# A change to a kernel

A Trainium2 kernel in raw Bass. Each change is traced through the code before it is run; then its result is given, and at the end why.

## The inputs

From the reference program:

~~~python
D_MODEL = 1024
BATCH = 1
SEQ = 256
DEPTH = 2
N_MIXERS = 4
ROPE_THETA = 500000.0
NORM_EPS = 1e-6
QBLK = 128
NEG_INF = -1e30
POS_BIG = 1e30
D_FF = ((-(-8 * D_MODEL // 3) + 255) // 256) * 256
NSA_HEAD_DIM = 64
NSA_HEADS = D_MODEL // NSA_HEAD_DIM
NSA_KV_HEADS = 4
CMP_LEN = 32
CMP_STRIDE = 16
CMP_HIDDEN = 4 * NSA_HEAD_DIM
SEL_LEN = 64
SEL_TOP = 16
NSA_WIN = 512
MLA_HEADS = 16
MLA_NOPE = 64
MLA_ROPE = 32
MLA_V = 64
MLA_Q_LORA = 768
MLA_KV_LORA = 256
SWA_HEADS = 16
SWA_KV_HEADS = 2
SWA_HEAD_DIM = 64
SWA_WIN = 128
DIFF_HEAD_DIM = 64
DIFF_HEADS = D_MODEL // (2 * DIFF_HEAD_DIM)
kernel_name = "hybrid_nsa_mla_swa_diff_interleaved"
~~~

The reference program's inputs, by name, type and shape:

~~~text
x: float32 [1, 256, 1024]
positions: int32 [1, 256]
ln_mix_pre: float32 [2, 1024]
ln_mix_post: float32 [2, 1024]
ln_ffn_pre: float32 [2, 1024]
ln_ffn_post: float32 [2, 1024]
ffn_w_gate: float32 [2, 1024, 2816]
ffn_w_up: float32 [2, 1024, 2816]
ffn_w_down: float32 [2, 2816, 1024]
nsa_w_in: float32 [1, 1024, 2608]
nsa_cmp_pe_k: float32 [1, 32, 64]
nsa_cmp_w1_k: float32 [1, 2048, 256]
nsa_cmp_w2_k: float32 [1, 256, 64]
nsa_cmp_pe_v: float32 [1, 32, 64]
nsa_cmp_w1_v: float32 [1, 2048, 256]
nsa_cmp_w2_v: float32 [1, 256, 64]
nsa_w_out: float32 [1, 1024, 1024]
mla_w_in: float32 [1, 1024, 1056]
mla_q_norm: float32 [1, 768]
mla_kv_norm: float32 [1, 256]
mla_w_q_up: float32 [1, 768, 1536]
mla_w_kv_up: float32 [1, 256, 2048]
mla_w_out: float32 [1, 1024, 1024]
swa_w_in: float32 [0, 1024, 1280]
swa_sinks: float32 [0, 16]
swa_w_out: float32 [0, 1024, 1024]
diff_w_in: float32 [0, 1024, 3072]
diff_lam_q1: float32 [0, 64]
diff_lam_k1: float32 [0, 64]
diff_lam_q2: float32 [0, 64]
diff_lam_k2: float32 [0, 64]
diff_subln: float32 [0, 128]
diff_w_out: float32 [0, 1024, 1024]
~~~

## The kernel

This version passes the check below. Parts that the changes do not touch are left out, as marked.

~~~python
import math
from contextlib import ExitStack
import concourse.bass as bass
from concourse import mybir
from concourse.alu_op_type import AluOpType as ALU
F32 = mybir.dt.float32
F32R = mybir.dt.float32r
I32 = mybir.dt.int32
ACT = mybir.ActivationFunctionType
AX = mybir.AxisListType
P = 128
SEQ, D, F = 256, 1024, 2816
T = SEQ // P
KC = D // P
EPS = 1e-6
NEG = -1e30
HD = 64
HEADS = 16
QUAD = 4
TURNS = HEADS // QUAD
UNITS = T * QUAD
KVW = 256
CMP_STRIDE, CMP_LEN = 16, 32
NCMP = SEQ // CMP_STRIDE - 1
CROWS = QUAD * NCMP
CK = CMP_LEN * HD // P
GATES = 3 * HEADS
NOPE, ROPE = 64, 32
DK = NOPE + ROPE
QLAT, KVLAT = 768, 256
QC, KVC = QLAT // P, KVLAT // P
FB = 256
STEPS = F // FB
SLOT = 2048
NSA_LINKS, MLA_LINKS = 29, 15
SEL_SCALE = HD ** -0.5
MLA_SCALE = DK ** -0.5
TWO_PI = 2 * math.pi
ROUND = 1.5 * 2.0 ** 23
def two_pi_parts():
    parts, rest = [], TWO_PI
    for _ in range(3):
        unit = 2.0 ** (math.floor(math.log2(rest)) - 7)
        part = math.floor(rest / unit) * unit
# ... lines 45 to 55 left out
MLA_IN = FFN0 + 3 * STEPS
# ... lines 57 to 61 left out
class Tally:
    def __init__(self, eng, sem):
        self.eng, self.sem, self.n, self.turn, self.per = eng, sem, 0, None, 0
    def link(self, ins):
        ins.then_inc(self.sem, 1)
        self.n += 1
        self.eng.wait_ge(self.sem, self.n if self.turn is None else self.turn * self.per + self.n)
    def enter(self, turn, per):
        self.turn, self.per, self.at = turn, per, self.n
# ... lines 71 to 73 left out
def trunk(nc, x, positions, inv_freq, gains, lat_gain, nsa_w_in, pe_k, pe_v, w1_k, w1_v, w2_k, w2_v, nsa_w_out,
          mla_w_in, w_q_up, w_kv_up, mla_w_out, w_gate_up, w_down, out):
    with ExitStack() as ctx:
        def sb(name, shape, dt=F32):
            return ctx.enter_context(nc.sbuf_tensor(name, shape, dt))
        sems = {}
        def sem(name):
            if name not in sems:
                sems[name] = ctx.enter_context(nc.semaphore(name))
            return sems[name]
        raw = [sb(f"raw{i}", [P, SLOT]) for i in range(3)]
        w_hi = [sb(f"w_hi{i}", [P, SLOT], F32R) for i in range(3)]
        w_lo = [sb(f"w_lo{i}", [P, SLOT], F32R) for i in range(3)]
        act_hi = sb("act_hi", [P, KC, SEQ], F32R)
        act_lo = sb("act_lo", [P, KC, SEQ], F32R)
        h = sb("h", [P, T, D])
        u = sb("u", [P, T, D])
        gain = sb("gain", [P, 4, D])
        stats = sb("stats", [P, 64])
        ident = sb("ident", [P, P])
        mask = sb("mask", [P, SEQ])
# ... lines 95 to 98 left out
        eps = sb("eps", [P, 1])
        warm = sb("warm", [P, 1])
        hidT_hi = sb("hidT_hi", [P, 2, SEQ], F32R)
        hidT_lo = sb("hidT_lo", [P, 2, SEQ], F32R)
        qs = sb("qs", [P, T, QUAD * DK])
        qT = sb("qT", [P, QUAD, SEQ])
        s_sb = sb("s_sb", [P, 2, 512])
        pT = sb("pT", [P, 2, 512])
        silu = pT[:, 0, :].rearrange("p (t n) -> p t n", t=T)
        hid = pT[:, 1, :].rearrange("p (t n) -> p t n", t=T)
        smax = sb("smax", [P, 2, 2])
        nmax = sb("nmax", [P, 2, 2])
        waited = sb("waited", [P, 1])
        rsum = sb("rsum", [P, T, QUAD, 3])
# ... lines 113 to 130 stand in the diff
        c2T = [a.rearrange("p (g s) -> p g s", g=4) for a in (kc2_, vc2_)]
        blkf = blkf_
        w2 = w2_.rearrange("p (v c n) -> p v c n", v=2, c=2)
        vbd = vbd_.rearrange("p (g n) -> p g n", g=TURNS)
        cs = cs_.rearrange("p (t n) -> p t n", t=T)
        hidc = hidc_.rearrange("p (v n) -> p v n", v=2)
        hidcT = hidcT_[:, 0:2 * CROWS].rearrange("p (c n) -> p c n", c=2)
        hidcT_rep = hidcT_[:, 2 * CROWS:].rearrange("p (c g i n) -> p c g i n", c=2, g=TURNS, i=QUAD)
        kcs, kcT, cT = small_[:, 0:64], small_[:, 64:124], small_[:, 128:256]
# ... lines 140 to 151 stand in the diff
        mv = mv_.rearrange("p (t n) -> p t n", t=T)
        pos_i = sb("pos_i", [P, T + 1], I32)
# ... lines 154 to 160 stand in the diff
        loaded = [sem(f"slot{i}_loaded") for i in range(3)]
        hi_ready, lo_ready, weights_used = sem("hi_ready"), sem("lo_ready"), sem("weights_used")
        def at(n, turn, more):
            return n + more if turn is None else turn * 3 + (n + more)
        def split_hi(act, n, width, turn=None):
            s = n % 3
            act.wait_ge(loaded[s], 16 * (n // 3 + 1) if turn is None else turn * 16 + 16 * (n // 3 + 1))
            if n >= 3:
                act.wait_ge(weights_used, at(n, turn, -2))
            act.activation(w_hi[s][:, 0:width], raw[s][:, 0:width], ACT.Copy).then_inc(hi_ready, 1)
        def split_lo(dve, n, width, turn=None):
            s = n % 3
            dve.wait_ge(hi_ready, at(n, turn, 1))
            dve.tensor_tensor(w_lo[s][:, 0:width], raw[s][:, 0:width], w_hi[s][:, 0:width].bitcast(F32),
                              ALU.subtract).then_inc(lo_ready, 1)
# ... lines 176 to 180 left out
        def take(pe, n, turn=None):
            pe.wait_ge(lo_ready, at(n, turn, 1))
        def product(pe, dst, a_hi, a_lo, b_hi, b_lo, start, stop):
            pe.matmul(dst, a_lo, b_hi, start=start, stop=False)
            pe.matmul(dst, a_hi, b_lo, start=False, stop=False)
            return pe.matmul(dst, a_hi, b_hi, start=False, stop=stop)
        def project(pe, n, dst, chunks, width, first=0, total=KC, base=0, ts=range(T), done=True):
            s = n % 3
            for c in range(chunks):
                for t in ts:
                    tok = slice(t * P, (t + 1) * P)
                    k = first + c
                    last = product(pe, dst[t], act_hi[:, base + k, tok], act_lo[:, base + k, tok],
                                   w_hi[s][:, c * width:(c + 1) * width], w_lo[s][:, c * width:(c + 1) * width],
                                   k == 0, k == total - 1)
            if done:
                last.then_inc(weights_used, 1)
            return last
        def project_wide(pe, n, stat_hi, stat_lo, first, start, stop, last_of=None):
            s = n % 3
            for t in range(T):
                for c in range(2):
                    for half in range(2):
                        lo = c * D + half * 512
# ... lines 205 to 209 left out
            last.then_inc(weights_used, 1)
        def wait_used(eng, n, turn=None):
            eng.wait_ge(weights_used, at(n, turn, 1))
# ... lines 213 to 215 left out
        squares = s_sb[:, 0, :]
        def root(tally, s, t, k, name):
            act = tally.eng
            tally.link(act.activation(stat(s, t, k + 2), stat(s, t, k), ACT.Copy, scale=1.0 / D, bias=EPS))
            act.activation(stat(s, t, k + 3), stat(s, t, k + 1), ACT.Sqrt, scale=1.0 / D,
                           bias=stat(s, t, k + 2)).then_inc(sem(f"{name}{s}"), 1)
        def pre_root(tally, s, t):
            act = tally.eng
            for half in range(2):
# ... lines 225 to 228 left out
                tally.link(act.activation(squares, h[:, t, half * 512:(half + 1) * 512], ACT.Square,
                                          accum_out=stat(s, t, half)))
            root(tally, s, t, 0, "pre_root")
        def post_root(tally, s, t, n):
# ... lines 233 to 237 left out
            for half in range(2):
# ... lines 239 to 243 left out
                ins = act.activation(squares, bank[4 + 2 * t + half][:], ACT.Square, accum_out=stat(s, t, 4 + half))
                if t == 0 and half == 0:
                    ins.then_inc(sem(f"half_squared{s}"), 1)
                    act.wait_ge(sem(f"half_squared{s}"), 1)
                else:
                    tally.link(ins)
# ... lines 250 to 255 left out
        def gained(dve, s, t, n):
# ... lines 257 to 259 left out
                wait_used(dve, n)
            g = (2 * s + 1) % 4
            wait_gain(dve, 2 * s + 1)
            for half in ((1, 0) if t == 0 else (0, 1)):
                if t == 0 and half == 0:
                    dve.wait_ge(sem(f"half_squared{s}"), 1)
                cols = slice(half * 512, (half + 1) * 512)
                dve.tensor_tensor(u[:, t, cols], bank[4 + 2 * t + half][:], gain[:, g, cols],
# ... lines 268 to 274 stand in the diff
            inverted[0] += 1
            tally.link(dve.tensor_scalar(mean, total, 1.0 / width, rest, ALU.mult, ALU.add))
# ... lines 277 to 283 stand in the diff
            invert(tally, stat(s, t, 7), stat(s, t, 5), D, stat(s, t, 6))
            dve.wait_ge(sem(f"gained{s}"), 2 * t + 2)
            for half in range(2):
                cols = slice(half * 512, (half + 1) * 512)
                dve.scalar_tensor_tensor(h[:, t, cols], u[:, t, cols], stat(s, t, 7), h[:, t, cols],
                                         ALU.mult, ALU.add).then_inc(sem(f"h_ready{s}"), 1)
        def pre_norm(tally, s, t):
            dve = tally.eng
            dve.wait_ge(sem(f"pre_root{s}"), t + 1)
            invert(tally, stat(s, t, 3), stat(s, t, 1), D, stat(s, t, 2))
            wait_gain(dve, 2 * s)
            for half in range(2):
                cols = slice(half * 512, (half + 1) * 512)
                dve.scalar_tensor_tensor(u[:, t, cols], h[:, t, cols], stat(s, t, 3), gain[:, 2 * s % 4, cols],
                                         ALU.mult, ALU.mult).then_inc(sem(f"u_ready{s}"), 1)
        def warm_root(act):
            act.activation(warm[:], eps[:], ACT.Sqrt)
        def boundary_act(tally, s, n):
# ... lines 302 to 305 left out
            turn_act(tally.eng, f"u{s + 1}", 0)
            pre_root(tally, s + 1, 1)
            turn_act(tally.eng, f"u{s + 1}", 1)
        def boundary_dve(tally, s, n):
# ... lines 310 to 314 left out
            turn_dve(tally.eng, f"u{s + 1}", 0)
            pre_norm(tally, s + 1, 1)
            turn_dve(tally.eng, f"u{s + 1}", 1)
        def turn_pe(pe, name, src, t, halves=range(2), ready=None):
            for b in halves:
                if ready is not None:
                    pe.wait_ge(sem(ready), 2 * t + b + 1)
                for c in range(4):
                    k = 4 * b + c
                    last = pe.transpose(bank[2 * t + b][:, c * P:(c + 1) * P], src(t, k), ident[:])
                last.then_inc(sem(f"{name}_turned"), 1)
        def act_part(a, t, b):
            return a[:, 4 * b:4 * b + 4, t * P:(t + 1) * P]
        def turn_act(act, name, t):
            for b in range(2):
                act.wait_ge(sem(f"{name}_turned"), 2 * t + b + 1)
                act.activation(act_part(act_hi, t, b), bank[2 * t + b][:].rearrange("p (c n) -> p c n", c=4),
                               ACT.Copy).then_inc(sem(f"{name}_hi"), 1)
        def turn_dve(dve, name, t):
            for b in range(2):
# ... lines 335 to 344 stand in the diff
            for m in shape:
                n *= m
            def tmp(k):
                rows_ = view.shape[0]
                a = rope_tmp[0:rows_, k, 0:n]
                if len(shape) == 3:
                    return a.rearrange("p (a b c) -> p a b c", a=shape[0], b=shape[1])
                if len(shape) == 2:
                    return a.rearrange("p (a b) -> p a b", a=shape[0])
                return a
            x1, x2 = view[..., 0:half], view[..., half:2 * half]
            tally.link(dve.tensor_tensor(tmp(0), x1, c, ALU.mult))
            tally.link(dve.tensor_tensor(tmp(1), x2, s, ALU.mult))
            tally.link(dve.tensor_tensor(tmp(2), x2, c, ALU.mult))
            tally.link(dve.tensor_tensor(tmp(3), x1, s, ALU.mult))
            tally.link(dve.tensor_tensor(x1, tmp(0), tmp(1), ALU.subtract))
            ins = dve.tensor_tensor(x2, tmp(2), tmp(3), ALU.add)
            if last_sem is None:
                tally.link(ins)
            else:
                ins.then_inc(last_sem, 1)
# ... lines 366 to 370 left out
        def _(sp):
            def load(n, src, turn=None):
                s = n % 3
                if n >= 3:
                    sp.wait_ge(lo_ready, at(n, turn, -2))
                chunks, width = src.shape[1], src.shape[2]
                dst = raw[s][:, 0:chunks * width].rearrange("p (c n) -> p c n", c=chunks)
                sp.dma_start(dst, src).then_inc(loaded[s], 16)
# ... lines 379 to 393 left out
            sp.dma_start(gain[:, 0, :], gains[0:1, :].to_broadcast([P, D])).then_inc(sem("first_gain_loaded"), 16)
# ... lines 395 to 432 left out
        def _(pool):
            pool.memset(eps[:], EPS).then_inc(sem("eps"), 1)
            pool.dma_start(pos_i[:], positions).then_inc(sem("pos_loaded"), 16)
            pool.dma_start(invf[:], inv_freq.to_broadcast([P, 16])).then_inc(sem("pos_loaded"), 16)
            pool.memset(ident[:], 0.0).then_inc(sem("ident0"), 1)
            pool.wait_ge(sem("ident0"), 1)
            pool.affine_select(out=ident[:], in_=ident[:], compare_op=ALU.not_equal, fill=1.0, base=0,
                               pattern=[[-1, P]], channel_multiplier=1).then_inc(sem("ident"), 1)
# ... lines 441 to 454 left out
            for t in range(T):
                base = t * P - (CMP_LEN - 1)
# ... lines 457 to 471 left out
            for i, used in enumerate(("u_ready0", "h_ready0", "u_ready1", "h_ready1")):
# ... lines 473 to 476 left out
                if i == 1:
                    pool.dma_start(lat_g[:], lat_gain.to_broadcast([P, D])).then_inc(sem("lat_gain_loaded"), 16)
            split_lo_on_pool(pool, FFN1 + 1)
        @block.tensor
        def _(pe):
            def project_rows(n, dst, chunks, width, total=KC, base=0, firsts=None):
                for t in range(T):
                    first = 0
                    for k, c in enumerate(chunks):
                        if t == 0:
                            take(pe, n + k)
                        last = project(pe, n + k, dst, c, width, first, total, base, [t], done=False)
                        first += c
                last.then_inc(weights_used, len(chunks))
                return last
# ... lines 492 to 517 left out
            def first_block(s, n):
# ... lines 519 to 522 left out
                for t in range(T):
                    for k in range(KC):
# ... lines 525 to 530 left out
                        i, c, tok = (n + k // 4) % 3, k % 4, slice(t * P, (t + 1) * P)
# ... lines 532 to 534 left out
                        if t == 1 and c == 3:
                            last.then_inc(weights_used, 1)
                    if t == 0:
                        turn_half(1, 1)
            def attend(m, turn, fill, opening=False):
# ... lines 540 to 581 left out
                def cmp_turn(t):
                    pe.transpose(bank[5][0:CROWS, 64:64 + P], cs[:, t, 0:CROWS], ident[:]).then_inc(sem("cmp_turned"), 1)
# ... lines 584 to 624 left out
            def wait_queries(m, turn):
                pe.wait_ge(sem(f"{m}_roped"), turn + 1)
                if m == "mla":
                    pe.wait_ge(sem("mla_kv_out"), (turn + 1) * 2 * T)
# ... lines 629 to 641 left out
            pe.wait_ge(sem("ident"), 1)
# ... lines 643 to 649 left out
            for v in range(2):
                for t in range(T):
                    for g in range(4):
                        src = kvc[:, t, (v * 4 + g) * 2 * HD:(v * 4 + g + 1) * 2 * HD]
# ... lines 654 to 658 left out
            pe.wait_ge(sem("blk_lo"), 1)
            pe.wait_ge(sem("c2T_v"), 2)
            def compress(v, n, dst):
                for half in range(2):
# ... lines 663 to 668 left out
                    last.then_inc(weights_used, 1)
# ... lines 670 to 672 left out
            for b in range(2):
                for t in range(T):
                    for g in range(QUAD):
                        lo = b * KVW + g * HD
# ... lines 677 to 680 left out
            pe.wait_ge(sem("blk_lo"), 2)
# ... lines 682 to 709 left out
            pe.transpose(bank[5][0:HD, 0:CROWS], kcs[0:CROWS, :], ident[0:CROWS, 0:CROWS]).then_inc(sem("kcmp_turned"), 1)
# ... lines 711 to 713 left out
            def q_fill(first, turn):
                def fill(n):
                    if n >= 4:
                        return
                    t, part = divmod(n, 2)
                    for k in range(4 * part, 4 * part + 4):
                        tile, c = divmod(k, 3)
                        if t == 0 and c == 0:
                            take(pe, first + tile, turn)
                        i, tok, cols = (first + tile) % 3, slice(t * P, (t + 1) * P), slice(c * KVW, (c + 1) * KVW)
                        last = product(pe, bank[6][:, t * KVW:(t + 1) * KVW], act_hi[:, k, tok], act_lo[:, k, tok],
                                       w_hi[i][:, cols], w_lo[i][:, cols], k == 0, k == KC - 1)
                    if n == 3:
                        last.then_inc(weights_used, 3)
                return fill
            attend("nsa", 0, None, opening=True)
            with pe.Fori(0, TURNS - 2) as turn:
                attend("nsa", turn, q_fill(NSA_Q1, turn))
            attend("nsa", TURNS - 2, q_fill(NSA_Q1 + 3 * (TURNS - 2), None))
            attend("nsa", TURNS - 1, None)
            def output(n, m, s):
                for t in range(T):
                    pe.wait_ge(sem(f"{m}_out"), T * (TURNS - 1) + t + 2)
                    turn_pe(pe, f"o{s}", u_chunk, t)
                pe.wait_ge(sem(f"o{s}_lo"), 2 * T)
                for k in range(4):
                    take(pe, n + k)
                    project_wide(pe, n + k, act_hi, act_lo, 2 * k, k == 0, k == 3, last_of=s if k == 3 else None)
# ... lines 742 to 762 stand in the diff
            wait_queries("mla", 0)
            turn_queries("mla")
            def up_fill(first, turn, to):
                def fill(n):
                    if n < 3:
                        for k in (2 * n, 2 * n + 1):
                            tile, c = divmod(k, 3)
                            if c == 0:
                                take(pe, first + tile, turn)
                            up_part(first + tile, QUAD * DK, c, 3 * tile, QC, 0, c == 2)
                    elif n < 5:
                        if n == 3:
                            take(pe, first + 2, turn)
# ... lines 776 to 788 stand in the diff
            attend("mla", TURNS - 2, up_fill(MLA_UP1 + 3 * (TURNS - 2), None, TURNS - 1))
            attend("mla", TURNS - 1, None)
            output(MLA_OUT, "mla", 2)
            ffn(FFN1, 3)
        @block.scalar
        def _(act):
            chain = Tally(act, sem("act_chain"))
            def copy(dst, src):
                return act.activation(dst, src, ACT.Copy)
            def output_norm_ffn(m, s, w_tiles, ffn_tiles):
                for t in range(T):
                    turn_act(act, f"o{s}", t)
# ... lines 801 to 805 left out
            def ffn(base, s):
# ... lines 807 to 810 left out
                def hidden_hi(j):
                    act.wait_ge(sem(f"hidden_turned{s}"), j + 1)
                    copy(hidT_hi[:].rearrange("p c s -> p (c s)"), bank[2][:]).then_inc(sem(f"hiddenT_hi{s}"), 1)
                gated(0, base + 1)
# ... lines 815 to 821 left out
            def attend(m, turn, last, first=None, loop_turn=None, splits=None):
                nsa = m == "nsa"
                branches = 2 if nsa else 1
                scale = SEL_SCALE if nsa else MLA_SCALE
                def exps(n):
# ... lines 827 to 829 left out
                    for b in range(branches):
                        v = s_sb[:, n % 2, b * keys:(b + 1) * keys]
                        ins = act.activation(v, v, ACT.Exp, bias=nmax[:, n % 2, b:b + 1], scale=scale,
                                             accum_out=rsum[:, t, i, b + 1:b + 2])
                    ins.then_inc(sem(f"{m}_exp"), 1)
# ... lines 835 to 838 left out
                def probs(n):
                    t = n // QUAD
                    width = branches * (t + 1) * P
                    act.wait_ge(sem(f"{m}_turned"), turn * UNITS + n + 1)
                    copy(pT[:, n % 2, 0:width], bank[2 + n % 2][:, 0:width]).then_inc(sem(f"{m}_probsT"), 1)
                def cmp_probs(t):
                    act.wait_ge(sem("cmp_turned"), turn * T + t + 1)
                    copy(cT[0:CROWS, :], bank[5][0:CROWS, 64:64 + P]).then_inc(sem("cmp_probsT"), 1)
                exps(0)
                exps(1)
                for n in range(UNITS):
# ... lines 850 to 858 left out
                    if not last:
                        if n == (3 if nsa else 2):
                            q_out(m, turn + 1, first + (2 if nsa else 1), loop_turn)
                        if not nsa and n == 4:
                            kv_out(turn + 1, first + 2, loop_turn)
                        if n in (4, 5):
                            splits(n - 4)
                        if n == 6:
                            queries_out(m, turn + 1)
                            splits(2)
            def q_out(m, to, n, turn=None):
                wait_used(act, n, turn)
                if m == "nsa":
                    for t in range(T):
# ... lines 873 to 886 stand in the diff
                for k in range(per):
                    t = k % T
                    act.wait_ge(sem(f"{m}_q_turned"), to * per + k + 1)
                    dst, src = (qT, bank[(0, 6 if m == "nsa" else 4)[t]]) if k < T else (mkT, bank[5 + t])
                    copy(dst[0:r, :, t * P:(t + 1) * P], src[0:r, :].rearrange("p (i s) -> p i s", i=QUAD)) \
                        .then_inc(sem(f"{m}_qT"), 1)
            act.wait_ge(sem("eps"), 1)
            warm_root(act)
            pre_root(chain, 0, 0)
            turn_act(act, "u0", 0)
# ... lines 897 to 900 left out
            turn_act(act, "u0", 1)
# ... lines 902 to 906 left out
            for t in range(T):
                copy(kvc[:, t, :].rearrange("p (g r n) -> p g r n", g=8, r=2),
                     bank[t][:].rearrange("p (g n) -> p g n", g=8).unsqueeze(2).to_broadcast([P, 8, 2, HD])) \
                    .then_inc(sem("kvc_out"), 1)
            split_hi(act, 4, SLOT)
            def ksv_out(b):
                wait_used(act, NSA_KV + 2 * b + 1)
                for t in range(T):
                    src = bank[2 * b + t]
                    copy(kstage[:, t, (b - 1) * KVW:b * KVW], src[:, 0:KVW]).then_inc(sem("ksv_out"), 1)
                    copy(vsw[:, t, b - 1, :], src[:, KVW:]).then_inc(sem("ksv_out"), 1)
# ... lines 918 to 920 left out
            for t in range(T):
                act.wait_ge(sem("c_turned"), t + 1)
                src = bank[6 + t][:].rearrange("p (g s) -> p g s", g=4)
                copy(c2T[0][0:HD, :, t * P:(t + 1) * P], src[0:HD]).then_inc(sem("c2T_k_half"), 1)
# ... lines 925 to 929 left out
            copy(blk_hi[:].rearrange("p c n -> p (c n)"), blkf).then_inc(sem("blk_hi"), 1)
# ... lines 931 to 939 left out
            copy(blk_hi[:].rearrange("p c n -> p (c n)"), blkf).then_inc(sem("blk_hi"), 1)
# ... lines 941 to 953 left out
            split_hi(act, 13, 2 * KVW)
            act.activation(hidc[0:CROWS, 1, :], bank[7][0:CROWS, 0:256], ACT.Gelu_apprx_tanh) \
# ... lines 956 to 958 left out
            for c in range(2):
                src = bank[3][:, c * 64:c * 64 + CROWS].rearrange("p (g n) -> p g n", g=TURNS)
                copy(hidcT_rep[:, c], src.unsqueeze(2).to_broadcast([P, TURNS, QUAD, NCMP])) \
                    .then_inc(sem("hidcT_out"), 1)
            split_hi(act, NSA_Q1, 3 * KVW)
            queries_out("nsa", 0)
            act.wait_ge(sem("kcmp_turned"), 1)
            copy(kcT[0:HD, :], bank[5][0:HD, 0:CROWS]).then_inc(sem("kcT_out"), 1)
            split_hi(act, NSA_Q1 + 1, 3 * KVW)
            split_hi(act, NSA_Q1 + 2, 2 * KVW)
            with act.Fori(0, TURNS - 2) as turn:
                attend("nsa", turn, False, NSA_Q1, turn,
                       lambda k: split_hi(act, NSA_Q1 + 3 + k, (3, 3, 2)[k] * KVW, turn))
            attend("nsa", TURNS - 2, False, NSA_Q1 + 3 * (TURNS - 2), None,
                   lambda k: split_hi(act, NSA_OUT + k, SLOT))
            attend("nsa", TURNS - 1, True)
            output_norm_ffn("nsa", 0, NSA_OUT, FFN0)
            hidden_hi = ffn(FFN0, 1)
            split_hi(act, MLA_IN, SLOT)
            hidden_hi(STEPS - 1)
            split_hi(act, MLA_IN + 1, SLOT)
# ... lines 980 to 1009 stand in the diff
            kv_out(0, MLA_UP0 + 2)
            split_hi(act, MLA_UP1 + 1, widths[1])
            queries_out("mla", 0)
            split_hi(act, MLA_UP1 + 2, widths[2])
            with act.Fori(0, TURNS - 2) as turn:
                attend("mla", turn, False, MLA_UP1, turn, lambda k: split_hi(act, MLA_UP1 + 3 + k, widths[k], turn))
            attend("mla", TURNS - 2, False, MLA_UP1 + 3 * (TURNS - 2), None,
                   lambda k: split_hi(act, MLA_OUT + k, SLOT))
            attend("mla", TURNS - 1, True)
# ... lines 1019 to 1024 left out
        def _(dve):
            chain = Tally(dve, sem("dve_chain"))
            def output_norm_ffn(s, w_tiles, ffn_tiles):
                for t in range(T):
                    turn_dve(dve, f"o{s}", t)
# ... lines 1030 to 1034 left out
            def ffn(base, s):
# ... lines 1036 to 1053 left out
            def attend(m, turn, last, splits=None, opening=False):
                nsa = m == "nsa"
                branches = 2 if nsa else 1
                scale = SEL_SCALE if nsa else MLA_SCALE
                def masked(n, turn=turn):
# ... lines 1059 to 1062 left out
                    for b in range(branches):
                        ins = dve.tensor_tensor_reduce(s_sb[:, n % 2, b * keys:(b + 1) * keys],
# ... lines 1065 to 1068 left out
                    dve.tensor_scalar(nmax[:, n % 2, 0:branches], smax[:, n % 2, 0:branches], -scale, None,
                                      ALU.mult).then_inc(sem(f"{m}_masked"), 1)
# ... lines 1071 to 1078 left out
                def out(t):
# ... lines 1080 to 1088 left out
                    if not nsa:
                        chain.link(dve.reciprocal(fac[:, t, :, 1], rsum[:, t, :, 1]))
                        values_done()
                        dve.tensor_tensor(dst, by_head(o[:, 0:KVW]), factor(1), ALU.mult).then_inc(sem("mla_out"), 1)
# ... lines 1093 to 1134 left out
            def rotate(m, to):
                dve.wait_ge(sem(f"{m}_q_out"), to * T + T)
# ... lines 1137 to 1166 left out
            dve.tensor_scalar(a1, a2, -1.0, math.pi / 2, ALU.mult, ALU.add).then_inc(sem("angles"), 1)
# ... lines 1168 to 1171 left out
            def block_sum(v):
                src = c2T[v]
                starts = src[:, :, 0:CMP_STRIDE * NCMP].rearrange("p g (n l) -> p l g n", l=CMP_STRIDE)
                for half in range(2):
                    part = src[:, :, CMP_STRIDE * half:CMP_STRIDE * (half + NCMP)] \
# ... lines 1177 to 1179 left out
                    ins = dve.tensor_tensor(dst, part, pe_, ALU.add)
                ins.then_inc(sem("blk_sum"), 1)
            def block_lo(v):
                dve.wait_ge(sem("blk_hi"), v + 1)
                dve.tensor_tensor(blk_lo[:].rearrange("p c n -> p (c n)"), blkf,
                                  blk_hi[:].rearrange("p c n -> p (c n)").bitcast(F32), ALU.subtract) \
                    .then_inc(sem("blk_lo"), 1)
# ... lines 1187 to 1191 left out
            for t in range(T):
                dve.wait_ge(sem("c_turned"), T + t + 1)
                src = bank[t][:].rearrange("p (g s) -> p g s", g=4)
# ... lines 1195 to 1226 left out
            chain.link(dve.tensor_copy(kcs[0:CROWS, :], bank[4][0:CROWS, 0:HD]))
            rope(chain, kcs[0:CROWS, :], 8, cos[0:CROWS, T, 0:16:2], sin[0:CROWS, T, 0:16:2], [8], sem("kcmp_roped"))
            dve.wait_ge(sem("vcmp_done"), 1)
            dve.wait_ge(sem("masks"), 2 * T + 2)
            for g in range(TURNS):
                ins = dve.tensor_tensor(
                    vbd[0:CROWS, g, :].rearrange("p (i n) -> p i n", i=QUAD),
                    bank[7][0:CROWS, g * HD:(g + 1) * HD].unsqueeze(1).to_broadcast([CROWS, QUAD, HD]),
                    blockmask[0:CROWS, :].unsqueeze(2).to_broadcast([CROWS, QUAD, HD]), ALU.mult)
            ins.then_inc(sem("nsa_out"), 1)
            dve.wait_ge(sem("masks"), 2 * T + 2)
            attend("nsa", 0, False, opening=True)
            split_lo(dve, NSA_Q1 + 1, 3 * KVW)
            split_lo(dve, NSA_Q1 + 2, 2 * KVW)
            with dve.Fori(0, TURNS - 2) as turn:
                chain.enter(turn, NSA_LINKS)
                attend("nsa", turn, False, lambda k: split_lo(dve, NSA_Q1 + 3 + k, (3, 3, 2)[k] * KVW, turn))
            chain.leave(TURNS - 2)
            attend("nsa", TURNS - 2, False, lambda k: split_lo(dve, NSA_OUT + k, SLOT))
            attend("nsa", TURNS - 1, True)
            output_norm_ffn(0, NSA_OUT, FFN0)
            hidden_lo = ffn(FFN0, 1)
            split_lo(dve, MLA_IN, SLOT)
            hidden_lo(STEPS - 1)
            boundary_dve(chain, 1, FFN0 + 3 * STEPS - 1)
# ... lines 1252 to 1270 stand in the diff
                                      lat[:, t, D:D + ROPE].unsqueeze(1).to_broadcast([P, QUAD, ROPE]))
            ins.then_inc(sem("mla_out"), 1)
# ... lines 1273 to 1279 stand in the diff
            split_lo(dve, MLA_UP1 + 1, widths[1])
            attend("mla", 0, False, opening=True)
            split_lo(dve, MLA_UP1 + 2, widths[2])
            with dve.Fori(0, TURNS - 2) as turn:
                chain.enter(turn, MLA_LINKS)
                attend("mla", turn, False, lambda k: split_lo(dve, MLA_UP1 + 3 + k, widths[k], turn))
            chain.leave(TURNS - 2)
            attend("mla", TURNS - 2, False, lambda k: split_lo(dve, MLA_OUT + k, SLOT))
            attend("mla", TURNS - 1, True)
# ... lines 1289 to 1294 left out
def kernel(x, positions, ln_mix_pre, ln_mix_post, ln_ffn_pre, ln_ffn_post, ffn_w_gate, ffn_w_up, ffn_w_down,
# ... lines 1296 to 1304 left out
    gate_up = stacked([np.asarray(w).reshape(layers, D, STEPS, FB) for w in (ffn_w_gate, ffn_w_up)], 3)
# ... lines 1306 to 1332 left out
~~~

## The check

Each version is built for the chip and then run in the instruction-level simulator with its race detector on. The run must end, and the outputs must be finite and agree with the reference within bounds. A version can fail by a data race, a semaphore race, a deadlock, NaN or inf, wrong values, a read of memory that it has not written, or a refusal by the build. The simulator fills memory that was never written with NaN and refuses most reads of bytes that still belong to an earlier tile.

## Change 1, to the kernel above

~~~diff
--- before.py
+++ after.py
@@ -113,18 +113,18 @@
         fac = sb("fac", [P, T, QUAD, 3])
         lat_g = sb("lat_g", [P, D])
         o_tmp = lat_g[:, 0:3 * KVW].rearrange("p (b n) -> p b n", b=3)
-        big = sb("big", [P, 12288])
+        big = sb("big", [P, 10240])
         def carve(sizes):
             at, parts = 0, []
             for n in sizes:
                 parts.append(big[:, at:at + n])
                 at += n
-            assert at <= 12288, at
+            assert at <= 10240, at
             return parts
-        kvc_, ks_, kT_, vs_, kc2_, vc2_, blkf_, w2_, vbd_, cs_, hidc_, hidcT_, small_ = carve(
-            [T * 1024, T * 512, QUAD * 512, T * 512, 4 * SEQ, 4 * SEQ, CK * CROWS, 2 * 2 * HD, TURNS * KVW, T * 64,
+        ks_, kT_, vs_, kc2_, vc2_, blkf_, w2_, vbd_, cs_, hidc_, hidcT_, small_ = carve(
+            [T * 512, QUAD * 512, T * 512, 4 * SEQ, 4 * SEQ, CK * CROWS, 2 * 2 * HD, TURNS * KVW, T * 64,
              2 * 256, 2 * CROWS + 2 * TURNS * CROWS, 448])
-        kvc = kvc_.rearrange("p (t n) -> p t n", t=T)
+        kvc = u[:]
         kstage = ks_.rearrange("p (t n) -> p t n", t=T)
         kT = kT_.rearrange("p (g n) -> p g n", g=QUAD)
         vsw = vs_.rearrange("p (t b n) -> p t b n", t=T, b=2)
@@ -140,12 +140,14 @@
         gates = small_[:, 256:256 + T * GATES].rearrange("p (t n) -> p t n", t=T)
         peT = small_[:, 352:384].rearrange("p (v c) -> p v c", v=2)
         cmax = small_[:, 384:388]
-        blk_hi = sb("blk_hi", [P, CK, CROWS], F32R)
-        blk_lo = sb("blk_lo", [P, CK, CROWS], F32R)
+        part_hi = sb("part_hi", [P, KC * SEQ], F32R)
+        part_lo = sb("part_lo", [P, KC * SEQ], F32R)
+        blk_hi, blk_lo = (a[:, 0:CK * CROWS].rearrange("p (c n) -> p c n", c=CK) for a in (part_hi, part_lo))
         cmask = sb("cmask", [P, T, NCMP])
         anyvalid = sb("anyvalid", [P, T])
         blockmask = sb("blockmask", [P, QUAD])
         lat_, mk_, mkT_, mv_ = carve([T * (D + ROPE), T * QUAD * DK, QUAD * SEQ, T * HEADS * HD])
+        lat_hi, lat_lo = (a[:].rearrange("p (c s) -> p c s", c=KC) for a in (part_hi, part_lo))
         lat = lat_.rearrange("p (t n) -> p t n", t=T)
         mk = mk_.rearrange("p (t i n) -> p t i n", t=T, i=QUAD)
         mkT = mkT_.rearrange("p (i s) -> p i s", i=QUAD)
@@ -154,7 +156,7 @@
         pos_f = sb("pos_f", [P, T + 1])
         invf = sb("invf", [P, 16])
         ang = sb("ang", [P, 3, (T + 1) * 16])
-        lstats = sb("lstats", [P, 8])
+        lstats = sb("lstats", [P, 12])
         bank = [ctx.enter_context(nc.psum_tensor(f"bank{i}", [P, 512], F32)) for i in range(8)]
         def rows(w, c0, n, cols):
             return w[c0 * P:(c0 + n) * P, cols].rearrange("(c p) n -> p c n", p=P)
@@ -268,7 +270,7 @@
                                   ALU.mult).then_inc(sem(f"gained{s}"), 1)
         newton = sb("newton", [P, 2])
         inverted = [0]
-        def invert(tally, root_, total, width, rest=EPS):
+        def invert(tally, root_, total, width, rest=EPS, done=None):
             dve = tally.eng
             mean, b = newton[:, 0:1], newton[:, 1:2]
             dve.reciprocal(root_, root_).then_inc(sem("inverted"), 1)
@@ -277,7 +279,11 @@
             dve.wait_ge(sem("inverted"), inverted[0])
             tally.link(dve.scalar_tensor_tensor(b, root_, mean, root_, ALU.mult, ALU.mult))
             tally.link(dve.tensor_scalar(b, b, -0.5, 1.5, ALU.mult, ALU.add))
-            tally.link(dve.tensor_tensor(root_, root_, b, ALU.mult))
+            ins = dve.tensor_tensor(root_, root_, b, ALU.mult)
+            if done is None:
+                tally.link(ins)
+            else:
+                ins.then_inc(done, 1)
         def post_norm(tally, s, t):
             dve = tally.eng
             dve.wait_ge(sem(f"post_root{s}"), t + 1)
@@ -335,10 +341,12 @@
                 dve.wait_ge(sem(f"{name}_hi"), 2 * t + b + 1)
                 dve.tensor_tensor(act_part(act_lo, t, b), bank[2 * t + b][:].rearrange("p (c n) -> p c n", c=4),
                                   act_part(act_hi, t, b).bitcast(F32), ALU.subtract).then_inc(sem(f"{name}_lo"), 1)
+        def lat_bank(t, b):
+            return bank[5 + t if b == 0 else (7, 0)[t]]
+        def lat_root(t, part):
+            return lstats[:, 6 + 2 * t + part:7 + 2 * t + part]
         def u_chunk(t, k):
             return u[:, t, k * P:(k + 1) * P]
-        def lat_chunk(t, k):
-            return lat[:, t, k * P:(k + 1) * P]
         def rope(tally, view, half, c, s, shape, last_sem=None):
             dve = tally.eng
             n = 1
@@ -742,21 +750,43 @@
             output(NSA_OUT, "nsa", 0)
             ffn(FFN0, 1)
             first_block(2, MLA_IN)
-            for half in range(2):
-                take(pe, MLA_IN + 2 + half)
-                project(pe, MLA_IN + 2 + half, [bank[2][:], bank[3][:]], 4, 512, 4 * half)
-            project_rows(MLA_IN + 4, [bank[4][:, t * ROPE:(t + 1) * ROPE] for t in range(T)], [KC], ROPE)
-            for t in range(T):
-                pe.wait_ge(sem("lat_ready"), t + 1)
-                turn_pe(pe, "lat", lat_chunk, t)
+            def turn_latents(t, b):
+                pe.wait_ge(sem("lat_ready"), 2 * b + t + 1)
+                for c in range(4):
+                    last = pe.transpose(lat_bank(t, b)[:, c * P:(c + 1) * P], lat[:, t, (4 * b + c) * P:(4 * b + c + 1) * P],
+                                        ident[:])
+                last.then_inc(sem("lat_turned"), 1)
+            def rotary_key(t):
+                return project(pe, MLA_IN + 4, [bank[4][:, a * ROPE:(a + 1) * ROPE] for a in range(T)], KC, ROPE, ts=[t],
+                               done=t == T - 1)
+            take(pe, MLA_IN + 2)
+            project(pe, MLA_IN + 2, [bank[2][:], bank[3][:]], 4, 512, 0)
+            for t in range(T):
+                turn_latents(t, 0)
+            take(pe, MLA_IN + 3)
+            project(pe, MLA_IN + 3, [bank[2][:], bank[3][:]], 4, 512, 4)
+            take(pe, MLA_IN + 4)
+            rotary_key(0)
+            for t in range(T):
+                turn_latents(t, 1)
+            rotary_key(1)
             pe.wait_ge(sem("lat_lo"), 2 * T)
+            def up_part(n, width, c, first, total, base, done):
+                for t in range(T):
+                    i, k, tok, cols = n % 3, first + c, slice(t * P, (t + 1) * P), slice(c * width, (c + 1) * width)
+                    last = product(pe, bank[5 + t][:, 0:width], lat_hi[:, base + k, tok], lat_lo[:, base + k, tok],
+                                   w_hi[i][:, cols], w_lo[i][:, cols], k == 0, k == total - 1)
+                if done:
+                    last.then_inc(weights_used, 1)
             def up_q(n, k, turn=None):
                 take(pe, n + k, turn)
-                project(pe, n + k, [bank[5][:, 0:QUAD * DK], bank[6][:, 0:QUAD * DK]], 3, QUAD * DK, 3 * k, QC)
+                for c in range(3):
+                    up_part(n + k, QUAD * DK, c, 3 * k, QC, 0, c == 2)
             def up_kv(n, to, turn=None):
                 take(pe, n + 2, turn)
                 pe.wait_ge(sem("mla_q_out"), to * T + T)
-                project(pe, n + 2, [bank[5][:], bank[6][:]], KVC, 512, 0, KVC, QC)
+                for c in range(KVC):
+                    up_part(n + 2, 512, c, 0, KVC, QC, c == KVC - 1)
             up_q(MLA_UP0, 0)
             up_q(MLA_UP0, 1)
             up_kv(MLA_UP0, 0)
@@ -776,13 +806,6 @@
                             pe.wait_ge(sem("mla_q_out"), to * T + T)
                         up_part(first + 2, 512, n - 3, 0, KVC, QC, n == 4)
                 return fill
-            def up_part(n, width, c, first, total, base, done):
-                for t in range(T):
-                    i, k, tok, cols = n % 3, first + c, slice(t * P, (t + 1) * P), slice(c * width, (c + 1) * width)
-                    last = product(pe, bank[5 + t][:, 0:width], act_hi[:, base + k, tok], act_lo[:, base + k, tok],
-                                   w_hi[i][:, cols], w_lo[i][:, cols], k == 0, k == total - 1)
-                if done:
-                    last.then_inc(weights_used, 1)
             attend("mla", 0, None, opening=True)
             with pe.Fori(0, TURNS - 2) as turn:
                 attend("mla", turn, up_fill(MLA_UP1, turn, turn + 1))
@@ -873,14 +896,16 @@
                         copy(qs[:, t, 0:KVW], bank[6][:, t * KVW:(t + 1) * KVW]).then_inc(sem("nsa_q_out"), 1)
                 else:
                     for t in range(T):
-                        copy(qs[:, t, :], bank[5 + t][:, 0:QUAD * DK]).then_inc(sem("mla_q_out"), 1)
+                        act.activation(qs[:, t, :], bank[5 + t][:, 0:QUAD * DK], ACT.Copy,
+                                       scale=lat_root(t, 0)).then_inc(sem("mla_q_out"), 1)
             def kv_out(to, n, turn=None):
                 wait_used(act, n, turn)
                 for t in range(T):
                     src = bank[5 + t][:].rearrange("p (i n) -> p i n", i=QUAD)
-                    copy(mk[:, t, :, 0:NOPE], src[:, :, 0:NOPE]).then_inc(sem("mla_kv_out"), 1)
-                    copy(mv[:, t, bass.ds(to * KVW, KVW)].rearrange("p (i n) -> p i n", i=QUAD), src[:, :, NOPE:]) \
-                        .then_inc(sem("mla_kv_out"), 1)
+                    act.activation(mk[:, t, :, 0:NOPE], src[:, :, 0:NOPE], ACT.Copy,
+                                   scale=lat_root(t, 1)).then_inc(sem("mla_kv_out"), 1)
+                    act.activation(mv[:, t, bass.ds(to * KVW, KVW)].rearrange("p (i n) -> p i n", i=QUAD),
+                                   src[:, :, NOPE:], ACT.Copy, scale=lat_root(t, 1)).then_inc(sem("mla_kv_out"), 1)
             def queries_out(m, to):
                 per = T if m == "nsa" else 2 * T
                 r = HD if m == "nsa" else DK
@@ -980,30 +1005,41 @@
             boundary_act(chain, 1, FFN0 + 3 * STEPS - 1)
             split_hi(act, MLA_IN + 2, SLOT)
             split_hi(act, MLA_IN + 3, SLOT)
+            def lat_squares(k, t, src):
+                return act.activation(squares[:, 0:src.shape[1]], src, ACT.Square,
+                                      accum_out=lstats[:, 3 * t + k:3 * t + k + 1])
+            def latents_hi(t, b):
+                act.wait_ge(sem("lat_turned"), 2 * b + t + 1)
+                copy(act_part(lat_hi, t, b), lat_bank(t, b)[:].rearrange("p (c n) -> p c n", c=4)) \
+                    .then_inc(sem("lat_hi"), 1)
             wait_used(act, MLA_IN + 1)
             for t in range(T):
-                copy(lat[:, t, 0:512], bank[t][:]).then_inc(sem("lat_out"), 1)
+                lat_squares(0, t, bank[t][:]).then_inc(sem("lat_squared"), 1)
+                act.wait_ge(sem("lat_squared"), t + 1)
             split_hi(act, MLA_IN + 4, KC * ROPE)
+            for t in range(T):
+                latents_hi(t, 0)
             wait_used(act, MLA_IN + 3)
             for t in range(T):
-                copy(lat[:, t, 512:1024], bank[2 + t][:]).then_inc(sem("lat_out"), 1)
+                chain.link(lat_squares(1, t, bank[2 + t][:, 0:QLAT - 512]))
+                lat_squares(2, t, bank[2 + t][:, QLAT - 512:]).then_inc(sem("lat_squared"), 1)
+                act.wait_ge(sem("lat_squared"), T + t + 1)
             split_hi(act, MLA_UP0, 3 * QUAD * DK)
-            act.wait_ge(sem("eps"), 1)
-            for t in range(T):
-                act.wait_ge(sem("lat_out"), 3 + t)
-                for part, (lo, hi) in enumerate(((0, QLAT), (QLAT, D))):
-                    k = 2 * t + part
-                    chain.link(act.activation(u[:, t, lo:hi], lat[:, t, lo:hi], ACT.Square,
-                                              accum_out=lstats[:, k:k + 1]))
-                    act.activation(lstats[:, 4 + k:5 + k], lstats[:, k:k + 1], ACT.Sqrt, scale=1.0 / (hi - lo),
-                                   bias=eps[:, 0:1]).then_inc(sem("lat_roots"), 1)
+            for t in range(T):
+                latents_hi(t, 1)
             wait_used(act, MLA_IN + 4)
             copy(lat[:, :, D:D + ROPE], bank[4][:, 0:T * ROPE].rearrange("p (t n) -> p t n", t=T)) \
                 .then_inc(sem("lat_out"), 1)
             split_hi(act, MLA_UP0 + 1, 3 * QUAD * DK)
             split_hi(act, MLA_UP0 + 2, KVC * 512)
             for t in range(T):
-                turn_act(act, "lat", t)
+                chain.link(act.activation(lstats[:, 10 + t:11 + t], lstats[:, 3 * t:3 * t + 1], ACT.Copy,
+                                          scale=1.0 / QLAT, bias=EPS))
+                act.activation(lat_root(t, 0), lstats[:, 3 * t + 1:3 * t + 2], ACT.Sqrt, scale=1.0 / QLAT,
+                               bias=lstats[:, 10 + t:11 + t]).then_inc(sem("lat_roots"), 1)
+                act.activation(lat_root(t, 1), lstats[:, 3 * t + 2:3 * t + 3], ACT.Sqrt, scale=1.0 / KVLAT,
+                               bias=eps[:]).then_inc(sem("lat_roots"), 1)
+            act.wait_ge(sem("lat_inverted"), 2 * T)
             widths = (3 * QUAD * DK, 3 * QUAD * DK, KVC * 512)
             q_out("mla", 0, MLA_UP0 + 1)
             split_hi(act, MLA_UP1, widths[0])
@@ -1252,19 +1288,26 @@
             wait_pool_split(dve, MLA_IN + 1)
             split_lo(dve, MLA_IN + 2, SLOT)
             split_lo(dve, MLA_IN + 3, SLOT)
+            dve.wait_ge(sem("lat_gain_loaded"), 16)
+            def latents_gained(t, b):
+                dve.wait_ge(sem("lat_squared"), 2 * b + t + 1)
+                dve.tensor_tensor(lat[:, t, 512 * b:512 * (b + 1)], bank[2 * b + t][:], lat_g[:, 512 * b:512 * (b + 1)],
+                                  ALU.mult).then_inc(sem("lat_ready"), 1)
+            def latents_lo(t, b):
+                dve.wait_ge(sem("lat_hi"), 2 * b + t + 1)
+                dve.tensor_tensor(act_part(lat_lo, t, b), lat_bank(t, b)[:].rearrange("p (c n) -> p c n", c=4),
+                                  act_part(lat_hi, t, b).bitcast(F32), ALU.subtract).then_inc(sem("lat_lo"), 1)
+            for t in range(T):
+                latents_gained(t, 0)
             split_lo(dve, MLA_IN + 4, KC * ROPE)
+            for t in range(T):
+                latents_lo(t, 0)
+            for t in range(T):
+                latents_gained(t, 1)
             split_lo(dve, MLA_UP0, 3 * QUAD * DK)
-            dve.wait_ge(sem("lat_gain_loaded"), 16)
-            for t in range(T):
-                dve.wait_ge(sem("lat_roots"), 2 * t + 2)
-                for part, (lo, hi) in enumerate(((0, QLAT), (QLAT, D))):
-                    root_ = lstats[:, 4 + 2 * t + part:5 + 2 * t + part]
-                    invert(chain, root_, lstats[:, 2 * t + part:2 * t + part + 1], hi - lo)
-                    ins = dve.scalar_tensor_tensor(lat[:, t, lo:hi], lat[:, t, lo:hi],
-                                                   root_, lat_g[:, lo:hi],
-                                                   ALU.mult, ALU.mult)
-                ins.then_inc(sem("lat_ready"), 1)
-            dve.wait_ge(sem("lat_out"), 5)
+            for t in range(T):
+                latents_lo(t, 1)
+            dve.wait_ge(sem("lat_out"), 1)
             rope(chain, lat[:, :, D:D + ROPE], 16, cos[:, 0:T, :], sin[:, 0:T, :], [T, 16])
             for t in range(T):
                 ins = dve.tensor_copy(mk[:, t, :, NOPE:],
@@ -1273,7 +1316,10 @@
             split_lo(dve, MLA_UP0 + 1, 3 * QUAD * DK)
             split_lo(dve, MLA_UP0 + 2, KVC * 512)
             for t in range(T):
-                turn_dve(dve, "lat", t)
+                for part, width in enumerate((QLAT, KVLAT)):
+                    dve.wait_ge(sem("lat_roots"), 2 * t + part + 1)
+                    invert(chain, lat_root(t, part), lstats[:, 3 * t + 1 + part:3 * t + 2 + part], width,
+                           lstats[:, 10 + t:11 + t] if part == 0 else EPS, sem("lat_inverted"))
             rotate("mla", 0)
             widths = (3 * QUAD * DK, 3 * QUAD * DK, KVC * 512)
             split_lo(dve, MLA_UP1, widths[0])
~~~

### Trace

1. The hunks, in order.
- `big` shrinks from 12288 to 10240 floats. `kvc` leaves the carve and becomes `u[:]`.
- `part_hi`/`part_lo` [P, 2048] F32R replace `blk_hi`/`blk_lo`, and also carry `lat_hi`/`lat_lo`.
- `lstats` grows from 8 to 12 columns.
- `invert` takes a `done` semaphore.
- `lat_bank` (banks 5, 6, 7, 0) and `lat_root` are new; `lat_chunk` goes.
- PE: latents are turned in halves between projections, `rotary_key` is split by t, and `up_part` reads `lat_hi`/`lat_lo`.
- ACT `q_out` and `kv_out` scale by `lat_root`.
- ACT: squares come from PSUM, with `latents_hi` and new roots. Semaphores are `lat_squared`, `lat_turned`, `lat_hi`, `lat_out`, `lat_roots`, `lat_inverted`.
- DVE: `latents_gained`, `latents_lo`, and the inverts move late.

2. Carve sizes. First carve: 1024+2048+1024+1024+1024+960+256+1024+128+512+600+448 = 10072, within 10240. Second: 2112+768+1024+2048 = 5952. Both asserts hold.

3. SBUF bytes per partition. `big` gives back 8192, and `blk_hi`/`blk_lo` give back 2·960·4 = 7680. The parts take 16384 and `lstats` 16 more. Net growth is 528. Printed tensors: w/raw 73728, act 16384, h and u 16384, gain 16384, stats/ident/mask 1792, hidT 4096, qs 3072, qT 4096, s_sb and pT 8192, lat_g 4096, big 40960, parts 16384, and about 1.3 KiB of small ones, near 206900. The Trainium skill's SBUF page gives about 208 KiB = 212992 usable. Lines 95 to 98 and 154 onward in part are left out, so the total cannot be closed exactly; a 528-byte growth against a printed slack near 6 KiB leaves only a small risk.

4. Does `kvc` in `u` overwrite normalized input still being transposed? ACT writes `kvc` after `turn_act(act, "u0", 1)`, which waits `u0_turned` up to 4. All PE reads of `u` have then finished, and those reads followed the DVE writes. The shape [P, 2, 1024] equals 8·2·64 per t. The next writers of `u` are DVE outputs; before them DVE executes `dve.wait_ge(sem("c_turned"), T + t + 1)`, covering transposes through v=1, t=1. No printed later reader of `kvc` exists. Closed on the printed lines.

5. Shifted carve overlaps. `lat`, `mk`, `mkT`, `mv` now lie over ks, kT, vs, kc2 and most of vc2. Those are NSA data, read before the NSA attention ends, and the MLA writers come after a complete FFN whose semaphores descend from it. `blk_hi` is read by PE in `compress`, and `lat_hi` is first written after `lat_turned`, later on the same PE queue. Closed.

6. `lstats` indices. Squares use 3t+k: 0..5. Roots use 6+2t+part: 6..9. Bias sums use 10, 11. There is no collision, and 12 columns suffice.

7. The arithmetic. k=0 covers latent columns 0:512, k=1 the first 256 of `bank[2+t]` (512:768), and k=2 the rest (768:1024). The query root is sqrt(s1/768 + (s0/768 + EPS)), and `invert` receives total s1 and rest column 10+t, the same mean. The KV root uses s2/256 + EPS. The token is the partition of banks 5+t, so scaling by `lat_root(t, part)` after the up projection equals scaling before it. Gain is applied in `latents_gained`. Rope on `qs` is linear and follows the scale. The rotary key was never normalized. Values agree.

8. First latent half. ACT waits tile MLA_IN+1 used, squares `bank[0]`, increments `lat_squared` to 1 and waits for it; then `bank[1]`, 2. DVE waits 1, then 2, and reads the same banks only after ACT. The `squares` rewrites are separated by those waits. `lat_ready` becomes 1, 2. PE meanwhile projects MLA_IN+2 into banks 2 and 3, then turns t=0 to bank 5 and t=1 to bank 6. Could the FFN outputs in banks 5 and 6 still be read? ACT's post squares and DVE's `gained` precede, on each queue, the instructions that produce `lat_ready`. Closed.

9. PE continues the open groups in banks 2 and 3 with MLA_IN+3. The transposes in between touch banks 5 and 6 only. The Trainium skill's PSUM page limits a first-flag clear to the bank written, so the partial sums keep their bits.

10. `rotary_key(0)` writes bank 4 columns 0:32 through k=0..7 complete. `rotary_key(1)` later writes 32:64; its start clears bits but not data, and the first group has ended. `weights_used` gets one increment, at t=1, as each tile needs.

11. Second half. ACT `wait_used(act, MLA_IN + 3)` passes, then `lat_squares(1)` is linked, `lat_squares(2)` brings `lat_squared` to 3, then 4. DVE reads `bank[2]` and `bank[3]` at 3 and 4, giving `lat_ready` 3, 4. PE turns into banks 7 and 0. Bank 0 was read by ACT and DVE before `lat_ready` 1; bank 7 was read before the boundary finished. `latents_hi` then `latents_lo` are ordered through `lat_hi` 1..4. PE waits `lat_lo` 4 before reusing 5 and 6.

12. Is there a wait cycle? DVE orders gained(0), lo of MLA_IN+4, latents_lo(0), gained(1), lo of MLA_UP0, latents_lo(1). ACT orders squares(0), hi of MLA_IN+4, latents_hi(0), squares(1), hi of MLA_UP0, latents_hi(1), rotary copy. PE needs lo of MLA_IN+3 for tile +3, and it precedes gained(0). Lo of MLA_IN+4 waits only for ACT's hi, whose `weights_used` threshold MLA_IN+2 is met. Hi of MLA_UP0 needs MLA_IN+3, hi of +1 needs MLA_IN+4, hi of +2 needs MLA_IN+5, given by `rotary_key(1)`. No cycle.

13. `lat_out` now has one increment, and DVE waits 1. The old waits for 3+t and 5 are gone with their increments. The removed ACT wait for `eps` stands earlier at the block's start.

14. Late roots. ACT links the Copy, then `lat_roots` runs 1..4 and DVE waits 2t+part+1. The last `invert` product is not linked; can the next `b` write overtake its read? The next `invert` waits on its own linked `tensor_scalar`, behind that product in a strict FIFO queue, before writing `b`. ACT waits `lat_inverted` 4 before the first scaled copy, so both roots are final for all turns. PE's `up_kv` waits `mla_q_out`, which follows; the inverts do not depend on it.

15. Operand rules. `latents_gained` and `latents_lo` each have one PSUM input and fp32 data. The [P,1] scale is a per-partition pointer operand, which the Trainium skill's ScalarE page allows. `up_part` indexes chunks 0..5 and 6..7, all written, F32R produced as F32R.

16. Weighing. No fault was found. The riskiest new access is `kvc` over `u`, closed by the `u0_turned` wait in `turn_act` and the DVE `c_turned` waits. The residue is the unseen part of the SBUF total and of the lines using `u`. The version is expected to pass.

Verdict before the run: it passes the check (chance of passing: 87 in 100).

### Result

The version passed the check.

## Why change 1 passed

A near version failed with a data race:

~~~text
RaceCondition: Single-core race (core 0)
READ(act_lo) without proper synchronization with prior op WRITE(act_lo) which is DVE instruction #548, but this READ is only synchronized with DVE instructions through #547.
Prior Instruction I-4399 : DVE TensorTensor wait:S[lat_hi]>=1 out=[dt.float32r@act_lo_set:[[2048, 128], [256, 4], [1, 128]]] in=[dt.float32@bank5_set:[[512, 128], [1, 512]], dt.float32@act_hi_set:[[2048, 128], [256, 4], [1, 128]]] op=AluOpType.subtract  update:S[lat_lo]++1
[cut]
~~~

From that version to this one (the hunks that bear on the fault; 3 others are left out):

~~~diff
--- before.py
+++ after.py
@@ -141,10 +141,12 @@
         peT = small_[:, 352:384].rearrange("p (v c) -> p v c", v=2)
         cmax = small_[:, 384:388]
-        blk_hi = sb("blk_hi", [P, CK, CROWS], F32R)
-        blk_lo = sb("blk_lo", [P, CK, CROWS], F32R)
+        part_hi = sb("part_hi", [P, KC * SEQ], F32R)
+        part_lo = sb("part_lo", [P, KC * SEQ], F32R)
+        blk_hi, blk_lo = (a[:, 0:CK * CROWS].rearrange("p (c n) -> p c n", c=CK) for a in (part_hi, part_lo))
         cmask = sb("cmask", [P, T, NCMP])
         anyvalid = sb("anyvalid", [P, T])
         blockmask = sb("blockmask", [P, QUAD])
         lat_, mk_, mkT_, mv_ = carve([T * (D + ROPE), T * QUAD * DK, QUAD * SEQ, T * HEADS * HD])
+        lat_hi, lat_lo = (a[:].rearrange("p (c s) -> p c s", c=KC) for a in (part_hi, part_lo))
         lat = lat_.rearrange("p (t n) -> p t n", t=T)
         mk = mk_.rearrange("p (t i n) -> p t i n", t=T, i=QUAD)
@@ -770,11 +772,20 @@
             rotary_key(1)
             pe.wait_ge(sem("lat_lo"), 2 * T)
+            def up_part(n, width, c, first, total, base, done):
+                for t in range(T):
+                    i, k, tok, cols = n % 3, first + c, slice(t * P, (t + 1) * P), slice(c * width, (c + 1) * width)
+                    last = product(pe, bank[5 + t][:, 0:width], lat_hi[:, base + k, tok], lat_lo[:, base + k, tok],
+                                   w_hi[i][:, cols], w_lo[i][:, cols], k == 0, k == total - 1)
+                if done:
+                    last.then_inc(weights_used, 1)
             def up_q(n, k, turn=None):
                 take(pe, n + k, turn)
-                project(pe, n + k, [bank[5][:, 0:QUAD * DK], bank[6][:, 0:QUAD * DK]], 3, QUAD * DK, 3 * k, QC)
+                for c in range(3):
+                    up_part(n + k, QUAD * DK, c, 3 * k, QC, 0, c == 2)
             def up_kv(n, to, turn=None):
                 take(pe, n + 2, turn)
                 pe.wait_ge(sem("mla_q_out"), to * T + T)
-                project(pe, n + 2, [bank[5][:], bank[6][:]], KVC, 512, 0, KVC, QC)
+                for c in range(KVC):
+                    up_part(n + 2, 512, c, 0, KVC, QC, c == KVC - 1)
             up_q(MLA_UP0, 0)
             up_q(MLA_UP0, 1)
@@ -1007,5 +1011,5 @@
             def latents_hi(t, b):
                 act.wait_ge(sem("lat_turned"), 2 * b + t + 1)
-                copy(act_part(act_hi, t, b), lat_bank(t, b)[:].rearrange("p (c n) -> p c n", c=4)) \
+                copy(act_part(lat_hi, t, b), lat_bank(t, b)[:].rearrange("p (c n) -> p c n", c=4)) \
                     .then_inc(sem("lat_hi"), 1)
             wait_used(act, MLA_IN + 1)
@@ -1292,6 +1296,6 @@
             def latents_lo(t, b):
                 dve.wait_ge(sem("lat_hi"), 2 * b + t + 1)
-                dve.tensor_tensor(act_part(act_lo, t, b), lat_bank(t, b)[:].rearrange("p (c n) -> p c n", c=4),
-                                  act_part(act_hi, t, b).bitcast(F32), ALU.subtract).then_inc(sem("lat_lo"), 1)
+                dve.tensor_tensor(act_part(lat_lo, t, b), lat_bank(t, b)[:].rearrange("p (c n) -> p c n", c=4),
+                                  act_part(lat_hi, t, b).bitcast(F32), ALU.subtract).then_inc(sem("lat_lo"), 1)
             for t in range(T):
                 latents_gained(t, 0)
~~~

The riskiest overlap is the new early turning of the latents. `latents_hi(t, 0)` and `latents_lo(t, 0)` run before PE finishes `rotary_key(0)` and `rotary_key(1)`, which read all eight chunks of `act_hi` and `act_lo`. This version writes `act_part(lat_hi, t, b)` and `act_part(lat_lo, t, b)`, held in `part_hi` and `part_lo`, and `up_part` reads those, so the normalized input stays intact.

The near version wrote the halves into `act_hi` and `act_lo`. Its message names DVE #548, which waits `lat_hi` >= 1, reads bank5 and writes four chunks of `act_lo`: `latents_lo(0, 0)`. The unnamed reader is likely `rotary_key(0)`. The MLA_IN+3 projection reads only chunks 4 to 7, while `take(pe, MLA_IN + 4)` covers DVE only through `split_lo(dve, MLA_IN + 4, KC * ROPE)`, issued just before `latents_lo`; that fits "through #547".

The kernel before the change also turned latents into `act_hi` and `act_lo`, but PE issued `turn_pe(pe, "lat", lat_chunk, t)` after `project_rows(MLA_IN + 4, ...)`. The deciding rule, from the message, is that a read must be synchronized with the earlier write of the same bytes. Making that read wait for the write would not rescue the near version, since the rotary key needs the old contents; with `act_hi` and `act_lo` as destination, the writes would have to come after the rotary key's reads, as they did before the change.

On a chip. No chip run of this version is shown, and a pass in the simulator leaves that open.

The trace in hindsight. The forecast was right. Steps 5 and 11 decided most of it: new destinations free of live NSA data, and ordered bank reuse and `lat_hi`/`lat_lo` counts. The trace never asked whether the early latent writes could meet PE's remaining reads of `act_hi` and `act_lo`, the risk that the separate buffers remove; step 16 ranked `kvc` over `u` first instead. Step 3 recounts to 528 bytes of growth, with 205568 bytes in the large printed tensors. The build settles its space doubt. Steps 3, 4 and 8 rested partly on left-out lines; the run showed no simulator fault there.

To carry over. When a stage's output is produced earlier, between projections that still read the stage's input, check each chunk of its destination against every input read that PE issues later, including small ones such as the rotary key.
